# A change to a kernel

A Trainium2 kernel in Tile. Each change is traced through the code before it is run; then its result is given, and at the end why.

## The inputs

From the reference program:

~~~python
D_MODEL = 1024
BATCH = 1
SEQ = 2048
DEPTH = 2
N_MIXERS = 2
N_ATTN_LAYERS = (DEPTH + 1) // 2
N_POOL_LAYERS = DEPTH // 2
N_HEADS = 16
QK_NOPE_DIM = 64
QK_ROPE_DIM = 32
V_HEAD_DIM = 64
Q_LORA_RANK = 256
KV_LORA_RANK = 128
ROPE_THETA = 10000.0
Q_BLOCK = 128
POOL_WINDOWS = (2, 4, 8, 16)
N_POOL_GROUPS = 4
POOL_GROUP_DIM = D_MODEL // N_POOL_GROUPS
N_EXPERT_GROUPS = 8
EXPERTS_PER_GROUP = 8
N_EXPERTS = N_EXPERT_GROUPS * EXPERTS_PER_GROUP
TOP_K_IN_GROUP = 2
D_EXPERT = 256
EXPERT_BLOCK = 128
DEEPNORM_ALPHA = (2 * DEPTH) ** 0.25
DEEPNORM_BETA = (8 * DEPTH) ** -0.25
LN_EPS = 1e-5
RMS_EPS = 1e-6
kernel_name = 'mla_pool_hier_moe_deepnorm'
_drawn_inputs = setup_inputs
def setup_inputs(seed: int = 0) -> dict:
    key = jax.random.key(seed)
    ks = jax.random.split(key, 24)
    f32 = jnp.float32
    nrm = lambda k, shape, s: jax.random.normal(k, shape, f32) * s
    LAT = Q_LORA_RANK + KV_LORA_RANK + QK_ROPE_DIM
    return {
        'x': jax.random.normal(ks[0], (BATCH, SEQ, D_MODEL), f32),
        'positions': (jnp.arange(SEQ, dtype=jnp.int32)[None, :]
                      + jax.random.randint(ks[1], (BATCH, 1), 0, 4096, dtype=jnp.int32)),
        'ln_g': 1.0 + nrm(ks[2], (DEPTH, 2, D_MODEL), 0.02),
        'ln_b': nrm(ks[3], (DEPTH, 2, D_MODEL), 0.02),
        'mla_w_in': nrm(ks[4], (N_ATTN_LAYERS, D_MODEL, LAT), D_MODEL ** -0.5),
        'mla_q_norm': 1.0 + nrm(ks[5], (N_ATTN_LAYERS, Q_LORA_RANK), 0.02),
        'mla_w_uq': nrm(ks[6], (N_ATTN_LAYERS, Q_LORA_RANK, N_HEADS * (QK_NOPE_DIM + QK_ROPE_DIM)), Q_LORA_RANK ** -0.5),
        'mla_kv_norm': 1.0 + nrm(ks[7], (N_ATTN_LAYERS, KV_LORA_RANK), 0.02),
        'mla_w_ukv': nrm(ks[8], (N_ATTN_LAYERS, KV_LORA_RANK, N_HEADS * (QK_NOPE_DIM + V_HEAD_DIM)), KV_LORA_RANK ** -0.5),
        'mla_w_o': nrm(ks[9], (N_ATTN_LAYERS, N_HEADS * V_HEAD_DIM, D_MODEL), (N_HEADS * V_HEAD_DIM) ** -0.5 * DEEPNORM_BETA),
        'pool_w': nrm(ks[10], (N_POOL_LAYERS, N_POOL_GROUPS, POOL_GROUP_DIM, POOL_GROUP_DIM), POOL_GROUP_DIM ** -0.5 * DEEPNORM_BETA),
        'pool_b': nrm(ks[11], (N_POOL_LAYERS, D_MODEL), 0.02),
        'pool_scale': 1.0 + nrm(ks[12], (N_POOL_LAYERS, D_MODEL), 0.1),
        'moe_w_grp': nrm(ks[13], (DEPTH, D_MODEL, N_EXPERT_GROUPS), D_MODEL ** -0.5),
        'moe_b_grp': nrm(ks[14], (DEPTH, N_EXPERT_GROUPS), 0.01),
        'moe_w_exp': nrm(ks[15], (DEPTH, D_MODEL, N_EXPERTS), D_MODEL ** -0.5),
        'moe_b_exp': nrm(ks[16], (DEPTH, N_EXPERTS), 0.01),
        'moe_w1': nrm(ks[17], (DEPTH, N_EXPERTS, D_MODEL, D_EXPERT), D_MODEL ** -0.5),
        'moe_w3': nrm(ks[18], (DEPTH, N_EXPERTS, D_MODEL, D_EXPERT), D_MODEL ** -0.5),
        'moe_w2': nrm(ks[19], (DEPTH, N_EXPERTS, D_EXPERT, D_MODEL), D_EXPERT ** -0.5 * DEEPNORM_BETA),
    }
def setup_inputs(seed=0):
    import zlib
    import numpy as np
    out = dict(_drawn_inputs(seed))
    spreads = {}
    factors = {'mla_q_norm': 8.0,
     'mla_kv_norm': 8.0,
     'pool_b': 3.723,
     'moe_b_grp': 7.327,
     'moe_b_exp': 26.989}
    for name, (base, spread) in spreads.items():
        noise = np.random.default_rng([zlib.crc32(name.encode()), seed]).standard_normal(out[name].shape)
        drawn = base * np.exp(spread * noise) if base else spread * noise
        out[name] = __import__('jax').numpy.asarray(drawn.astype(out[name].dtype))
    for name, factor in factors.items():
        out[name] = (out[name] * factor).astype(out[name].dtype)
    return out
~~~

## The kernel

This version passes the check below. Parts that the changes do not touch are left out, as marked.

~~~python
import math
from contextlib import ExitStack
import numpy as np
import concourse.bass as bass
import concourse.tile as tile
from concourse import mybir
F32 = mybir.dt.float32
F32R = mybir.dt.float32r
BF16 = mybir.dt.bfloat16
I32 = mybir.dt.int32
U32 = mybir.dt.uint32
AF = mybir.ActivationFunctionType
ALU = mybir.AluOpType
AX = mybir.AxisListType
PSUM = bass.MemoryType.PSUM
DRAM = bass.MemoryType.DRAM
P = 128
S = 2048
D = 1024
NT = S // P
ND = D // P
NE = 64
NP = NE // 2
HP = P // 2
NFLEX = 3
# ... lines 26 to 31 stand in the diff
NF = F // P
EMPTY = 1.0e6
H = 16
DN = 64
DR = 32
DV = 64
QL = 256
KL = 128
LAT = QL + KL + DR
DQ = DN + DR
TB = 512
NB = S // TB
SCALE = DQ ** -0.5
# ... lines 45 to 49 left out
class Consts:
    pass
def make_consts(tc, pool):
    nc = tc.nc
    c = Consts()
    c.ident = pool.tile([P, P], F32, name="ident")
    nc.gpsimd.memset(c.ident, 1.0)
    nc.gpsimd.affine_select(c.ident, c.ident, pattern=[[-1, P]], compare_op=ALU.is_equal, fill=0.0,
                            base=0, channel_multiplier=1)
    c.ones = pool.tile([P, P], F32, name="ones")
    nc.gpsimd.memset(c.ones, 1.0)
# ... lines 61 to 63 left out
    nc.gpsimd.affine_select(c.trib, c.onesb, pattern=[[1, P]], compare_op=ALU.is_gt, fill=0.0,
                            base=0, channel_multiplier=-1)
    c.triinc = pool.tile([P, P], F32, name="triinc")
    nc.gpsimd.affine_select(c.triinc, c.ones, pattern=[[1, P]], compare_op=ALU.is_ge, fill=0.0,
                            base=0, channel_multiplier=-1)
    c.fold = pool.tile([P, P], F32, name="fold")
    nc.gpsimd.affine_select(c.fold[:, 0:HP], c.ones[:, 0:HP], pattern=[[-1, HP]], compare_op=ALU.is_equal, fill=0.0,
                            base=0, channel_multiplier=1)
    nc.gpsimd.affine_select(c.fold[:, HP:], c.ones[:, HP:], pattern=[[1, HP]], compare_op=ALU.is_equal, fill=0.0,
                            base=HP + 1 - P - HP, channel_multiplier=1)
    c.iotai = pool.tile([P, P], I32, name="iotai")
    nc.gpsimd.iota(c.iotai, pattern=[[1, P]], base=0, channel_multiplier=0)
# ... lines 76 to 78 left out
    nc.gpsimd.iota(c.toki, pattern=[[P, NT]], base=1, channel_multiplier=1)
# ... lines 80 to 95 left out
    for _ in range(n):
        yield
def split(nc, hi, lo, src, lo_engine=None):
    nc.scalar.copy(hi, src)
    (lo_engine or nc.vector).tensor_tensor(lo, src, hi.bitcast(F32), op=ALU.subtract)
# ... lines 101 to 111 left out
def rope_tables(tc, pool, w, positions, invf, rsign):
    nc = tc.nc
    g, v = nc.gpsimd, nc.vector
    cos_all = pool.tile([P, S], F32, name="cos")
    sin_all = pool.tile([P, S], F32, name="sin")
    fr = pool.tile([P, 2], F32, name="fr")
    nc.scalar.dma_start(fr[:, 0:1], invf)
    nc.scalar.dma_start(fr[:, 1:2], rsign)
    def block(b):
        sl = slice(b * TB, (b + 1) * TB)
        cos, sin = cos_all[:, sl], sin_all[:, sl]
        pi = w.tile([P, TB], I32, name="posi", bufs=1)
        nc.scalar.dma_start(pi, positions[sl].partition_broadcast(P))
        ang = w.tile([P, TB], F32, name="ang", bufs=1)
        g.tensor_scalar(ang, pi, fr[:, 0:1], 0.0, op0=ALU.mult, op1=ALU.add)
        k = w.tile([P, TB], F32, name="turns", bufs=1)
        magic = 12582912.0
        g.tensor_scalar(k, ang, 1.0 / TWO_PI, magic, op0=ALU.mult, op1=ALU.add)
        g.tensor_scalar(k, k, -magic, 1.0, op0=ALU.add, op1=ALU.mult)
        yield
        c1 = 6.28125
        c2 = float(np.float32(round((TWO_PI - c1) * 2 ** 21) / 2 ** 21))
        c3 = TWO_PI - c1 - c2
        for cc in (c1, c2, c3):
            v.scalar_tensor_tensor(ang, k, -cc, ang, op0=ALU.mult, op1=ALU.add)
        yield
        v.tensor_scalar(k, ang, PI_LO, -PI_LO, op0=ALU.min, op1=ALU.max)
        v.tensor_scalar(cos, ang, math.pi / 2, None, op0=ALU.add)
        v.tensor_scalar(ang, cos, math.pi, -TWO_PI, op0=ALU.is_gt, op1=ALU.mult)
        g.tensor_tensor(ang, cos, ang, op=ALU.add)
        yield
        v.tensor_scalar(ang, ang, PI_LO, -PI_LO, op0=ALU.min, op1=ALU.max)
        yield
        nc.scalar.activation(sin, k, AF.Sin)
        nc.scalar.activation(cos, ang, AF.Sin)
        yield
# ... lines 148 to 161 stand in the diff
            nc.sync.dma_start(xr[t], I["xT"][:, t * P:t * P + 256].rearrange("(k p) t -> p k t", p=P))
        def wtiles(pool, shape, nm):
            return [pool.tile(shape, F32R, name=nm + s, bufs=1) for s in "HL"]
        def wsplit(wt, ap, lo_engine=None, width=1024):
            for i in range(wt[0].shape[1]):
                for j in range(0, wt[0].shape[2], width):
                    n = min(width, wt[0].shape[2] - j)
                    raw = pa.tile([P, 1024], F32, name="wraw", bufs=3)
                    nc.sync.dma_start(raw[:, :n], ap[i * P:(i + 1) * P, j:j + n])
                    yield
                    split(nc, wt[0][:, i, j:j + n], wt[1][:, i, j:j + n], raw[:, :n], lo_engine)
        win = wtiles(pa, [P, ND, LAT], "win")
        wuq = wtiles(p1, [P, QL // P, H * DQ], "wuq")
        wkv = wtiles(p1, [P, 1, H * (DN + DV)], "wkv")
# ... lines 176 to 182 stand in the diff
            if t % 2 == 0 and t not in xr:
                load_x(t)
            yield from wait_stages(4)
            xH = pa.tile([P, ND, P], F32R, name="xH")
            xL = pa.tile([P, ND, P], F32R, name="xL")
            src = xr[t - t % 2][:, :, (t % 2) * P:(t % 2 + 1) * P]
            for h in range(2):
                hs = slice(4 * h, 4 * h + 4)
                split(nc, xH[:, hs], xL[:, hs], src[:, hs])
                yield
            pl = psa.tile([P, LAT], F32, name="pl")
            for k in range(ND):
                for n, (a, w) in enumerate(((xH, win[0]), (xL, win[0]), (xH, win[1]))):
                    nc.tensor.matmul(pl, a[:, k, :], w[:, k, :], start=(k == 0 and n == 0), stop=(k == ND - 1 and n == 2))
                if k % 2:
                    yield
            sq = pa.tile([P, QL], F32, name="sq", bufs=1)
            ss = pa.tile([P, 2], F32, name="ss")
            nc.scalar.activation(sq, pl[:, 0:QL], AF.Square, accum_out=ss[:, 0:1])
            nc.scalar.activation(sq[:, 0:KL], pl[:, QL:QL + KL], AF.Square, accum_out=ss[:, 1:2])
            yield
            rs = pa.tile([P, 2], F32, name="rs")
            for i, n in enumerate((QL, KL)):
                nc.vector.tensor_scalar(rs[:, i:i + 1], ss[:, i:i + 1], 1.0 / n, RMS_EPS, op0=ALU.mult, op1=ALU.add)
                rsqrt(nc, pa, rs[:, i:i + 1])
            yield
            ln = pa.tile([P, LAT], F32, name="ln")
            nc.vector.tensor_scalar(ln[:, QL:QL + KL], pl[:, QL:QL + KL], rs[:, 1:2], None, op0=ALU.mult)
            nc.vector.tensor_copy(ln[:, QL + KL:], pl[:, QL + KL:])
            nc.scalar.activation(ln[:, 0:QL], pl[:, 0:QL], AF.Copy, scale=rs[:, 0:1])
            yield
            if tt == 0:
                cc[b] = (p2.tile([P, 3, TB], F32R, name="cH"), p2.tile([P, 3, TB], F32R, name="cL"),
                         p2.tile([DR, TB], F32, name="kr", bufs=1))
            cH, cL, kr = cc[b]
            pc = psa.tile([P, 4, P], F32, name="pc")
            for i in range(3):
                nc.tensor.transpose(pc[:, i, :], ln[:, i * P:(i + 1) * P], c.ident)
            nc.tensor.transpose(pc[:DR, 3, :], ln[:, QL + KL:], c.ident)
            yield
            sl = slice(tt * P, (tt + 1) * P)
            for i in range(3):
                nc.scalar.activation(cH[:, i, sl], pc[:, i, :], AF.Copy, scale=gq[:, i:i + 1])
# ... lines 226 to 230 left out
        def proj(b, col, w, ks, c0):
            cH, cL, kr = cc[b]
            pt = ps.tile([P, TB], F32, name="pt", bufs=4)
# ... lines 234 to 260 left out
        def key(b, tb, i):
            pt = proj(b, i, wkv, 1, 2)
            yield
            yield from halves(pt, K[:, 2 * i:2 * i + 2, :, tb].rearrange("s h d t -> (h d) s t"))
        def query(b, tb, i):
            pt = proj(b, i, wuq, 2, 0)
            yield
            yield from halves(pt, QN[:, 2 * i:2 * i + 2, :, tb].rearrange("s h d t -> (h d) s t"))
        def query_rope(b, tb, i):
            pt = proj(b, H // 2 + i, wuq, 2, 0)
            yield
            y = p2.tile([P, TB], F32, name="qy")
            yield from rope(y, pt, P, tb)
            yield from halves(y, QR[:, 4 * i:4 * i + 4, :, tb].rearrange("s h d t -> (h d) s t"))
        def value(b, tb, tt):
            cH, cL, kr = cc[b]
            v = p2.tile([P, H * DV], F32, name="v")
            sl = slice(tt * P, (tt + 1) * P)
            pvs = []
            for j in range(2):
                pv = ps.tile([P, TB], F32, name="pt", bufs=4)
                pvs.append(pv)
                cs = slice(H * DN + j * TB, H * DN + (j + 1) * TB)
                for n, (a, w) in enumerate(((cH, wkv[0]), (cL, wkv[0]), (cH, wkv[1]))):
                    nc.tensor.matmul(pv, a[:, 2, sl], w[:, 0, cs], start=(n == 0), stop=(n == 2))
            yield
            nc.scalar.copy(v[:, 0:TB], pvs[0])
            nc.vector.tensor_copy(v[:, TB:], pvs[1])
            t0 = b * TB + tt * P
            nc.sync.dma_start(V[t0:t0 + P, :], v)
        def jobs(b):
            tb = slice(b * TB, (b + 1) * TB)
            a = (b, tb)
# ... lines 294 to 300 left out
        def at(slot, g):
            starts.setdefault(slot, []).append(g)
        load_x(0)
        at(0, wsplit(win, I["w_in"]))
        for t in range(4):
            at(4 + 4 * t, latents(t))
        at(10, wsplit(wkv, I["w_ukv"]))
        at(14, wsplit(wuq, I["w_uq"]))
        base = 4 + 4 * 3 + 17
        per = 27
        for b in range(NB):
            at(max(0, base + b * per - 10), rope_block(b))
            for i, j in enumerate(jobs(b)):
                at(base + b * per + i, j)
# ... lines 315 to 320 stand in the diff
        nc = tc.nc
        self.tc, self.nc, self.c = tc, nc, c
        self.work, self.psum = work, psum
        self.wr = pool.tile([P, ND, NG + NE], F32, name="wr")
        nc.sync.dma_start(self.wr[:, :, 0:NG], w_grp.rearrange("(k p) g -> p k g", p=P))
        nc.sync.dma_start(self.wr[:, :, NG:], w_exp.rearrange("(k p) g -> p k g", p=P))
        self.br = pool.tile([P, NG + NE], F32, name="br")
        nc.scalar.dma_start(self.br[:, 0:NG], b_grp.partition_broadcast(P))
        nc.scalar.dma_start(self.br[:, NG:], b_exp.partition_broadcast(P))
        self.ohsum = pool.tile([P, NE], BF16, name=f"ohsum{tag}")
        nc.gpsimd.memset(self.ohsum, 0.0)
        self.exp_ = pool.tile([P, NT, 2], F32, name=f"rexp{tag}")
        self.pos = pool.tile([P, NT, 2], F32, name=f"rpos{tag}")
        self.val = pool.tile([P, NT, 2, 2], F32, name=f"rval{tag}")
        for k in range(2):
            nc.gpsimd.tensor_scalar(self.val[:, :, k, 0], c.tok1, 1.0, float(k * S), op0=ALU.mult, op1=ALU.add)
        self.ptab = psum1.tile([P, 2, NE], F32, name="ptab")
    def tile(self, t, xT):
        nc, c, w = self.nc, self.c, self.work
        pl = self.psum.tile([P, NG + NE], F32, name="plog")
        for k in range(ND):
            nc.tensor.matmul(pl, xT(k), self.wr[:, k, :], start=(k == 0), stop=(k == ND - 1))
        yield
        lg = w.tile([P, NG + NE], F32, name="lg", bufs=4)
        nc.vector.tensor_tensor(lg, pl, self.br, op=ALU.add)
# ... lines 346 to 357 left out
        nc.scalar.activation(ge, lg[:, 0:NG], AF.Exp, bias=ngm, accum_out=gs)
        yield
        tmp = w.tile([P, NJ, NG], F32, name="esel", bufs=4)
        nc.vector.tensor_tensor(tmp, lg[:, NG:].rearrange("p (g j) -> p j g", g=NG),
                                goh.unsqueeze(1).broadcast_to([P, NJ, NG]), op=ALU.mult)
        es = w.tile([P, NJ], F32, name="es", bufs=4)
        nc.vector.tensor_reduce(es, tmp, axis=AX.X, op=ALU.add)
# ... lines 365 to 378 left out
        ps = w.tile([P, 1], F32, name="ps", bufs=4)
        nc.scalar.activation(pe, em[:, 0:2], AF.Exp, bias=nem, accum_out=ps)
        den = w.tile([P, 1], F32, name="den", bufs=4)
        nc.vector.tensor_tensor(den, ps, gs, op=ALU.mult)
# ... lines 383 to 397 left out
        nc.vector.tensor_tensor(rk, oh, pr.unsqueeze(1).broadcast_to([P, 2, NE]), op=ALU.mult)
        nc.vector.tensor_reduce(self.pos[:, t, :], rk, axis=AX.X, op=ALU.add)
        yield
        for k in range(2):
# ... lines 402 to 404 left out
            nc.vector.tensor_tensor(ov, oh[:, k, :].unsqueeze(1).broadcast_to([P, 2, NE]),
                                    self.val[:, t, k, :].unsqueeze(2).broadcast_to([P, 2, NE]), op=ALU.mult)
            nc.tensor.matmul(self.ptab, ohp, ov, start=(t == 0 and k == 0), stop=(t == NT - 1 and k == 1))
    def finish(self, pool, tag):
        nc, c, w = self.nc, self.c, self.work
        tab = w.tile([P, 2, NE], F32, name="ftab", bufs=1)
        nc.vector.tensor_copy(tab, self.ptab)
        pf = self.psum.tile([P, 2, NP], F32, name="plog")
        nc.tensor.matmul(pf, c.fold, tab[:, :, NP:], start=True, stop=True)
        fb = w.tile([P, 2, NP], F32, name="ffb", bufs=1)
        nc.vector.tensor_copy(fb, pf)
        sh, own = slice(HP, P), slice(0, HP)
        for v in range(2):
            nc.vector.scalar_tensor_tensor(fb[sh, v, :], tab[sh, 0, 0:NP], 0.5, fb[sh, v, :], op0=ALU.is_lt, op1=ALU.mult)
        self.gate = pool.tile([P, NE], F32, name=f"gate{tag}")
        nc.vector.tensor_copy(self.gate[:, 0:NP], tab[:, 1, 0:NP])
        nc.vector.tensor_copy(self.gate[own, NP:], fb[sh, 1, :])
        nc.vector.tensor_copy(self.gate[sh, NP:], fb[own, 1, :])
        val = w.tile([P, 2, NP], F32, name="fval", bufs=1)
        nc.gpsimd.memset(val, 0.0)
        nc.vector.tensor_copy(val[own, 0, :], tab[own, 0, 0:NP])
        nc.vector.tensor_tensor(val[sh, 0, :], tab[sh, 0, 0:NP], fb[sh, 0, :], op=ALU.add)
        nc.vector.tensor_copy(val[own, 1, :], fb[own, 0, :])
        self.isrc, self.idst = slot_rows(nc, w, pool, val.rearrange("p a b -> p (a b)"), NE, tag)
def slot_rows(nc, w, pool, val, n, tag):
# ... lines 430 to 432 left out
    nc.vector.tensor_scalar(em, v, 0.5, EMPTY, op0=ALU.is_lt, op1=ALU.mult)
    d = w.tile([P, n], F32, name="srd", bufs=1)
    nc.vector.scalar_tensor_tensor(d, v, -1.0, em, op0=ALU.add, op1=ALU.add)
    hi = w.tile([P, n], F32, name="srh", bufs=1)
    nc.vector.tensor_scalar(hi, d, S - 0.5, float(-S), op0=ALU.is_gt, op1=ALU.mult)
    s = w.tile([P, n], F32, name="srs", bufs=1)
    nc.vector.tensor_tensor(s, d, hi, op=ALU.add)
    idst = pool.tile([P, n], I32, name=f"idst{tag}")
    nc.vector.tensor_copy(idst, d)
# ... lines 442 to 605 stand in the diff
        nc.vector.tensor_scalar(nm, total[:, 0:1], total[:, 1:2], -1.0 / D, op0=ALU.add, op1=ALU.mult)
    else:
        nc.vector.tensor_scalar(nm, total, -1.0 / D, None, op0=ALU.mult)
    yield
    sq = w.tile([P, D], BF16, name="lnsq", bufs=1)
    rs = w.tile([P, 1], F32, name="lnrs", bufs=4)
    nc.scalar.activation(sq, z, AF.Square, bias=nm, accum_out=rs)
    yield
    nc.vector.tensor_scalar(rs, rs, 1.0 / D, LN_EPS, op0=ALU.mult, op1=ALU.add)
    rsqrt(nc, w, rs)
    nb = w.tile([P, 1], F32, name="lnnb", bufs=4)
    nc.vector.tensor_tensor(nb, nm, rs, op=ALU.mult)
    yield
    nc.scalar.activation(z, z, AF.Identity, bias=nb, scale=rs)
class Norm:
    def __init__(self, tc, pool, work, g, b, tag):
        nc = tc.nc
        self.nc, self.work = nc, work
        self.g = pool.tile([P, D], F32, name=f"lng{tag}")
        self.b = pool.tile([P, D], F32, name=f"lnb{tag}")
        nc.scalar.dma_start(self.g, g.partition_broadcast(P))
        nc.scalar.dma_start(self.b, b.partition_broadcast(P))
    def __call__(self, dst, z, total):
        nc = self.nc
        yield from normalize(nc, self.work, z, total)
# ... lines 631 to 634 left out
def transposed(nc, c, ps, work, x, out):
    xT = work.tile([P, ND, P], F32, name="rxT")
    out.append(xT)
    for half in range(2):
        pt = ps.tile([P, 4, P], F32, name="rpt", bufs=2)
        for j in range(4):
            k = half * 4 + j
            nc.tensor.transpose(pt[:, j, :], x[:, k * P:(k + 1) * P], c.ident)
        yield
        nc.scalar.copy(xT[:, half * 4:half * 4 + 4, :], pt)
class OutWeights:
    def __init__(self, tc, I, pool):
        self.nc, self.w_o = tc.nc, I["w_o"]
        self.parts = [self.pair(pool, k) for k in range(NWO)]
# ... lines 649 to 651 left out
    def fill(self, k, raw):
        self.nc.sync.dma_start(raw, self.w_o[k * P:(k + 1) * P, :])
        split(self.nc, *self.parts[k], raw)
def output_projection(tc, c, I, wo, OT, X1, rt_pool, prefetch):
    nc = tc.nc
    with ExitStack() as ctx:
        p1 = ctx.enter_context(tc.tile_pool(name="op1", bufs=1, reuse_waits="tile"))
        ps = ctx.enter_context(tc.tile_pool(name="op_ps", bufs=2, space=PSUM, reuse_waits="tile"))
        ps1 = ctx.enter_context(tc.tile_pool(name="op_ps1", bufs=1, space=PSUM, reuse_waits="tile"))
        w = ctx.enter_context(tc.tile_pool(name="op2", bufs=2, reuse_waits="tile"))
        for k in range(NWO, ND):
            wo.parts.append(wo.pair(p1, k))
            wo.fill(k, w.tile([P, D], F32, name="z", bufs=4))
        rt = Router(tc, c, rt_pool, w, ps, ps1, I["w_grp"][0], I["b_grp"][0], I["w_exp"][0], I["b_exp"][0], "0")
        norm = Norm(tc, p1, w, I["ln_g"][0, 0], I["ln_b"][0, 0], "00")
        def token_tile(t):
# ... lines 668 to 692 left out
            yield from rt.tile(t, lambda k: xT[0][:, k, :])
# ... lines 694 to 712 left out
class PoolMixer:
    def __init__(self, tc, c, I, pool):
        self.tc, self.c, self.I = tc, c, I
        self.band = [pool.tile([P, 4, P], F32, name=f"band{i}") for i in range(3)]
        self.pw = pool.tile([P, 4, 2, F], F32, name="pw")
        self.ag = pool.tile([P, D], F32, name="ag")
        self.gcol = pool.tile([P, ND], F32, name="gcol")
        self.cpair = pool.tile([P, D], F32R, name="cpair")
        self.csel = pool.tile([P, P], F32R, name="csel")
    def build(self, row, square):
        nc, c, I = self.tc.nc, self.c, self.I
# ... lines 724 to 728 left out
        for g, win in enumerate((2, 4, 8, 16)):
            yield
            first, same, before = (b[:, g, :] for b in self.band)
            nc.gpsimd.affine_select(same, c.ones, pattern=[[1, P]], compare_op=ALU.is_ge, fill=0.0,
                                    base=0, channel_multiplier=-1)
            nc.gpsimd.affine_select(same, same, pattern=[[-1, P]], compare_op=ALU.is_gt, fill=0.0,
                                    base=win, channel_multiplier=1)
# ... lines 736 to 742 left out
            nc.gpsimd.affine_select(before, before, pattern=[[-1, P]], compare_op=ALU.is_gt, fill=0.0,
                                    base=win - P, channel_multiplier=1)
# ... lines 745 to 764 left out
def pool_layer(tc, c, I, mixer, X1, Y, X3, rt_pool, prefetch):
    nc = tc.nc
    with ExitStack() as ctx:
        p1 = ctx.enter_context(tc.tile_pool(name="pl1", bufs=1, reuse_waits="tile"))
        ps = ctx.enter_context(tc.tile_pool(name="pl_ps", bufs=2, space=PSUM, reuse_waits="tile"))
        ps1 = ctx.enter_context(tc.tile_pool(name="pl_ps1", bufs=1, space=PSUM, reuse_waits="tile"))
        w = ctx.enter_context(tc.tile_pool(name="pl2", bufs=2, reuse_waits="tile"))
# ... lines 772 to 774 left out
        def token_tile(t):
# ... lines 776 to 785 left out
            for half in range(2):
                pt = ps1.tile([P, 4, P], F32, name="rpt", bufs=2)
                for j in range(4):
                    k = half * 4 + j
                    ks = slice(k * P, (k + 1) * P)
# ... lines 791 to 828 left out
class Moe:
    def __init__(self, tc, c, X, Y, w1, w3, w2, wpool, tag):
        self.tc, self.nc, self.c = tc, tc.nc, c
        self.X, self.Y = X, Y
        self.w1, self.w3, self.w2 = w1, w3, w2
        self.wpool, self.tag = wpool, tag
        self.ahead = 3
        self.w, self.scat = {}, []
# ... lines 837 to 868 left out
            pt = self.psum.tile([P, 4, P], F32, name="pt", bufs=2)
# ... lines 870 to 876 left out
        pt = self.psum.tile([P, ND, HP], F32, name="ptb", bufs=1)
# ... lines 878 to 896 left out
    def turn_h(self, h, which=0):
        nc = self.nc
        pt = self.psum.tile([P, NF, P], F32, name="pt2", bufs=1)
# ... lines 900 to 913 left out
            py = self.psum.tile([P, 512], F32, name="py", bufs=2)
# ... lines 915 to 926 left out
    def main(self, rt, pool, psum, aside=None):
# ... lines 928 to 939 left out
        for i in range(NE + 1):
            p, side = i // 2, i % 2
# ... lines 942 to 970 left out
    def counts(self):
# ... lines 972 to 991 left out
        nc.vector.tensor_reduce(ov, cmp, axis=AX.X, op=ALU.add)
# ... lines 993 to 997 left out
        member, after = col("member", NE), col("after", NE)
        nc.vector.tensor_scalar(member, c.iota[:NE, 0:NE], cum[:, 0:1], None, op0=ALU.is_ge)
        nc.vector.tensor_scalar(after, c.iota[:NE, 0:NE], cum[:, 1:2], None, op0=ALU.is_ge)
        nc.vector.tensor_tensor(member, member, after, op=ALU.subtract)
# ... lines 1002 to 1028 left out
    def table(self, expert, first, tag):
# ... lines 1030 to 1032 left out
        vs = pool.tile([P, NT * 2, 2], F32, name="vs", bufs=1)
# ... lines 1034 to 1037 left out
        pt = self.psum.tile([P, NF, P], F32, name="pt2", bufs=1)
# ... lines 1039 to 1048 left out
    def overflow(self):
# ... lines 1050 to 1052 left out
        with tc.If(n > 0):
# ... lines 1054 to 1058 left out
            for j in range(NFLEX + 1):
                if j < NFLEX:
                    h = self.up(xT.pop(j), 0, w[j][0], self.flex[j][0])
# ... lines 1062 to 1064 left out
                if j > 0:
                    self.scatter(self.down(hT.pop(j - 1), w[j - 1][1]), self.flex[j - 1][2])
# ... lines 1067 to 1069 left out
        with tc.For_i(0, n):
# ... lines 1071 to 1074 left out
            nc.vector.tensor_tensor(jm, self.bl, joh.unsqueeze(1).broadcast_to([P, 2, NE]), op=ALU.mult)
            eb = pool.tile([P, 2], F32, name="eb", bufs=1)
            nc.vector.tensor_reduce(eb, jm, axis=AX.X, op=ALU.add)
# ... lines 1078 to 1085 left out
def program(tc, I, out):
    nc = tc.nc
    with ExitStack() as ctx:
        dp = ctx.enter_context(tc.tile_pool(name="dram", bufs=1, space=DRAM))
        cp = ctx.enter_context(tc.tile_pool(name="consts", bufs=1, reuse_waits="tile"))
        X1 = dp.tile([S, D], F32, name="X1")
        X3 = dp.tile([S, D], F32, name="X3")
        Y = [dp.tile([2 * S, D], F32, name=f"Y{i}") for i in range(2)]
        QN = dp.tile([2, H, DN, S], F32, name="QN")
        QR = dp.tile([2, H, DR, S], F32, name="QR")
        K = dp.tile([2, H, DN, S], F32, name="K")
        KR = dp.tile([2, DR, S], F32, name="KR")
        V = dp.tile([S, H * DV], F32, name="V")
# ... lines 1099 to 1109 stand in the diff
            with tc.tile_pool(name="mp", bufs=2, reuse_waits="tile") as mp, tc.tile_pool(name="mps", bufs=2, space=PSUM, reuse_waits="tile") as mps:
                aside = mixer and mixer.build(lambda: mp.tile([P, D], F32, name="y", bufs=2),
                                              lambda: mp.tile([P, P], F32, name="ohv", bufs=2))
                moe[i].main(rt, mp, mps, aside)
                moe[i].overflow()
        rt = output_projection(tc, c, I, wo, OT, X1, rp, moe[0].prefetch())
        wos.close()
        with tc.tile_pool(name="mix", bufs=1, reuse_waits="tile") as mix:
            mixer = PoolMixer(tc, c, I, mix)
            experts(0, rt, mixer)
            rt = pool_layer(tc, c, I, mixer, X1, Y[0], X3, rp, moe[1].prefetch())
        experts(1, rt)
        with tc.tile_pool(name="fin1", bufs=1, reuse_waits="tile") as p1, tc.tile_pool(name="fin2", bufs=3, reuse_waits="tile") as w:
            norm = Norm(tc, p1, w, I["ln_g"][1, 1], I["ln_b"][1, 1], "11")
            def token_tile(t):
                sl = slice(t * P, (t + 1) * P)
                z = []
                yield from residual(nc, w, X3, Y[1], sl, z)
                o = w.tile([P, D], F32, name="fo")
                yield from norm(o, *z)
                nc.sync.dma_start(out[sl, :], o)
            run_slots({t: [token_tile(t)] for t in range(NT)})
def kernel(**inputs):
    import concourse.bacc as bacc
    from concourse.bass_utils import run_bass_kernel_spmd
    a = {k: np.asarray(v) for k, v in inputs.items()}
    w_in = a["mla_w_in"][0]
    w_uq = a["mla_w_uq"][0].reshape(QL, H, DQ)
    w_ukv = a["mla_w_ukv"][0].reshape(KL, H, DN + DV)
    rot = w_uq[:, :, DN:]
    freq = np.power(np.float32(10000.0), -np.arange(0, DR, 2, dtype=np.float32) / np.float32(DR))
    arrays = {
        "xT": a["x"][0].T,
        "x": a["x"][0],
        "positions": a["positions"][0],
        "invf": np.tile(freq, P // (DR // 2))[:, None],
        "rsign": np.tile(np.repeat(np.float32([-1, 1]), DR // 2), P // DR)[:, None],
        "w_in": w_in,
        "w_uq": np.concatenate([w_uq[:, :, :DN].reshape(QL, -1), rot.reshape(QL, -1)], axis=1),
        "w_ukv": np.concatenate([w_ukv[:, :, :DN].reshape(KL, -1), w_ukv[:, :, DN:].reshape(KL, -1)], axis=1),
# ... lines 1150 to 1167 left out
    I = {k[3:-5]: nc.dram_tensor(k, v.shape, mybir.dt.from_np(v.dtype), kind="ExternalInput").ap()
# ... lines 1169 to 1174 left out
~~~

## The check

Each version is built for the chip and then run in the instruction-level simulator with its race detector on. The run must end, and the outputs must be finite and agree with the reference within bounds. A version can fail by a data race, a semaphore race, a deadlock, NaN or inf, wrong values, a read of memory that it has not written, or a refusal by the build. The simulator fills memory that was never written with NaN and refuses most reads of bytes that still belong to an earlier tile. Tile gives a tile its slot at its first write; tiles of one tag take their slots in the order in which the code first writes them, while other ready work may be reordered; a deadlock over slots is found when the kernel is built. The race detector takes semaphore waits and drains, with what follows from them, as order. Queue order serves between TensorE's matmuls and transposes, except in the row-tile case below; on another engine it does not order a compute instruction's write after an earlier compute instruction's read, whatever the distance. It also counts as data races, when nothing orders them, two engines on one PSUM bank and 32-partition quadrant, reads included; two matmuls from different row tiles of one tiling mode into one bank and quadrant; and two Pool instructions in which different Q7 cores both read or both write the same 16 partitions, the cores being counted from each operand's start partition. A wait on an engine's compute instruction covers its earlier compute instructions. Most reads of SBUF or PSUM bytes last written under another tensor's name are refused, padding included.

## Change 1, to the kernel above

~~~diff
--- before.py
+++ after.py
@@ -26,6 +26,7 @@
 FLEX_AT = (12, 24, 36)
 FAR = 8192
 NWO = 5
+LATE = 2
 NG = 8
 NJ = 8
 F = 256
@@ -148,14 +149,14 @@
         g.tensor_scalar(sin, sin, fr[:, 1:2], 0.0, op0=ALU.mult, op1=ALU.add)
     return cos_all, sin_all, block
 SWAP = [(i + DR // 2) % DR for i in range(DR)]
-def projections(tc, c, I, QN, QR, K, KR, V):
+def projections(tc, c, I, QN, QR, K, KR, V, after):
     nc = tc.nc
-    with ExitStack() as ctx:
-        pa = ctx.enter_context(tc.tile_pool(name="pj0", bufs=2, reuse_waits="tile"))
-        p1 = ctx.enter_context(tc.tile_pool(name="pj1", bufs=1, reuse_waits="tile"))
-        p2 = ctx.enter_context(tc.tile_pool(name="pj2", bufs=2, reuse_waits="tile"))
-        psa = ctx.enter_context(tc.tile_pool(name="pj_ps0", bufs=2, space=PSUM, reuse_waits="tile"))
-        ps = ctx.enter_context(tc.tile_pool(name="pj_ps", bufs=2, space=PSUM, reuse_waits="tile"))
+    with ExitStack() as ctx, ExitStack() as ctxa:
+        pa = ctxa.enter_context(tc.tile_pool(name="pj0", bufs=2, reuse_waits="tile"))
+        psa = ctxa.enter_context(tc.tile_pool(name="pj_ps0", bufs=2, space=PSUM, reuse_waits="tile"))
+        p1 = ctx.enter_context(tc.tile_pool(name="pj1", bufs=1, side="right", reuse_waits="tile"))
+        p2 = ctx.enter_context(tc.tile_pool(name="pj2", bufs=2, side="right", reuse_waits="tile"))
+        ps = ctx.enter_context(tc.tile_pool(name="pj_ps", bufs=2, side="right", space=PSUM, reuse_waits="tile"))
         xr = {}
         def load_x(t):
             xr[t] = pa.tile([P, ND, 256], F32, name="xr")
@@ -176,7 +177,7 @@
         gq = p1.tile([P, 3], F32, name="gq")
         nc.scalar.dma_start(gq[:, 0:2], I["q_norm"].rearrange("(k p) -> p k", p=P))
         nc.scalar.dma_start(gq[:, 2:3], I["kv_norm"].rearrange("(k p) -> p k", p=P))
-        cos, sin, rope_block = rope_tables(tc, p1, p2, I["positions"], I["invf"], I["rsign"])
+        cos, sin, rope_block = rope_tables(tc, p1, pa, I["positions"], I["invf"], I["rsign"])
         cc = {}
         def latents(t):
             b, tt = divmod(t, TB // P)
@@ -315,6 +316,12 @@
             if b + 1 < NB:
                 for i in range(4):
                     at(base + b * per - 11 + 7 * i, latents(4 * b + 4 + i))
+        def behind():
+            ctxa.close()
+            for i, _ in enumerate(after()):
+                if i % 2:
+                    yield
+        at(base + 3 * per + LATE, behind())
         run_slots(starts)
 class Router:
     def __init__(self, tc, c, pool, work, psum, psum1, w_grp, b_grp, w_exp, b_exp, tag):
@@ -442,164 +449,187 @@
     isrc = pool.tile([P, n], I32, name=f"isrc{tag}")
     nc.vector.tensor_copy(isrc, s)
     return isrc, idst
-def attention(tc, c, QN, QR, K, KR, V, M, OT, wo):
-    nc = tc.nc
-    with ExitStack() as ctx:
-        p0 = ctx.enter_context(tc.tile_pool(name="at0", bufs=1, reuse_waits="tile"))
-        pq = ctx.enter_context(tc.tile_pool(name="atq", bufs=2, reuse_waits="tile"))
-        p1 = ctx.enter_context(tc.tile_pool(name="at1", bufs=1, reuse_waits="tile"))
-        p2 = ctx.enter_context(tc.tile_pool(name="at2", bufs=2, reuse_waits="tile"))
-        psm = ctx.enter_context(tc.tile_pool(name="at_psm", bufs=2, space=PSUM, reuse_waits="tile"))
-        pso = ctx.enter_context(tc.tile_pool(name="at_pso", bufs=2, space=PSUM, reuse_waits="tile"))
-        ps = ctx.enter_context(tc.tile_pool(name="at_ps", bufs=2, space=PSUM, reuse_waits="tile"))
-        identb = p0.tile([P, P], BF16, name="identb")
-        nc.vector.tensor_copy(identb, c.ident)
-        maskb = p0.tile([P, P], BF16, name="maskb")
-        nc.gpsimd.memset(maskb, 0.0)
-        nc.gpsimd.affine_select(maskb, maskb, pattern=[[-1, P]], compare_op=ALU.is_ge, fill=-1.0e30,
+class Attention:
+    def __init__(self, tc, c, QN, QR, K, KR, V, M, OT):
+        self.tc, self.nc, self.c = tc, tc.nc, c
+        self.QN, self.QR, self.K, self.KR, self.V, self.M, self.OT = QN, QR, K, KR, V, M, OT
+        self.kt, self.vs, self.qs, self.live = {}, {}, {}, {}
+        self.ready, self.loaded = set(), set()
+        self.order = [(hp, b) for hp in range(H // 2) for b in range(NB)]
+        self.ctx = ExitStack()
+        self.maxima_of_all = self.all_maxima()
+    def pool(self, name, bufs, **kw):
+        return self.ctx.enter_context(self.tc.tile_pool(name=name, bufs=bufs, reuse_waits="tile", **kw))
+    def begin(self):
+        nc, c = self.nc, self.c
+        self.p0 = p0 = self.pool("at0", 1)
+        self.pq = self.pool("atq", 2)
+        self.psm = self.pool("at_psm", 2, space=PSUM)
+        self.identb = p0.tile([P, P], BF16, name="identb")
+        nc.vector.tensor_copy(self.identb, c.ident)
+        self.maskb = p0.tile([P, P], BF16, name="maskb")
+        nc.gpsimd.memset(self.maskb, 0.0)
+        nc.gpsimd.affine_select(self.maskb, self.maskb, pattern=[[-1, P]], compare_op=ALU.is_ge, fill=-1.0e30,
                                 base=0, channel_multiplier=1)
-        maskt = p0.tile([P, P], BF16, name="maskt")
-        nc.gpsimd.memset(maskt, 0.0)
-        nc.gpsimd.affine_select(maskt, maskt, pattern=[[1, P]], compare_op=ALU.is_ge, fill=-1.0e30,
+        self.maskt = p0.tile([P, P], BF16, name="maskt")
+        nc.gpsimd.memset(self.maskt, 0.0)
+        nc.gpsimd.affine_select(self.maskt, self.maskt, pattern=[[1, P]], compare_op=ALU.is_ge, fill=-1.0e30,
                                 base=0, channel_multiplier=-1)
-        kt = [(p0, p1)[i // 2].tile([DQ + 1, 2, S], F32R, name=f"k{i}") for i in range(4)]
-        for i in range(4):
-            nc.vector.memset(kt[i][DQ:DQ + 1, 0].bitcast(F32), 1.0)
-        vs, qs, ready = {}, {}, set()
-        def load_pair(hp, b):
-            tb = slice(b * TB, (b + 1) * TB)
-            if b == 0:
-                vs[hp] = pq.tile([P, NT, P], F32, name="vt")
-            for h in (2 * hp, 2 * hp + 1):
-                nc.sync.dma_start(kt[h % 4][0:DN, :, tb].bitcast(F32), K[:, h, :, tb].rearrange("s d t -> d s t"))
-                if h < 4:
-                    nc.sync.dma_start(kt[h][DN:DQ, :, tb].bitcast(F32), KR[:, :, tb].rearrange("s d t -> d s t"))
-            nc.sync.dma_start(vs[hp][:, 4 * b:4 * b + 4, :],
-                              V[tb, hp * P:(hp + 1) * P].rearrange("(t p) d -> p t d", p=P))
-        def load_queries(hp, b):
-            tb = slice(b * TB, (b + 1) * TB)
-            q = pq.tile([DQ + 1, 2, 2, TB], F32R, name="q", bufs=4)
-            qs[hp, b] = q
+        self.new_keys(p0, 0, 1)
+        self.load_queries(0, 0)
+        for b in range(NB - 1):
+            self.load_pair(0, b)
+            yield
+            for _ in range(8 * (b + 1) + 1):
+                next(self.maxima_of_all)
+                yield
+    def new_keys(self, pool, *heads):
+        for h in heads:
+            self.kt[h] = pool.tile([DQ + 1, 2, S], F32R, name=f"k{h}")
+            self.nc.vector.memset(self.kt[h][DQ:DQ + 1, 0].bitcast(F32), 1.0)
+    def load_pair(self, hp, b):
+        nc = self.nc
+        tb = slice(b * TB, (b + 1) * TB)
+        self.loaded.add((hp, b))
+        if b == 0:
+            self.vs[hp] = self.pq.tile([P, NT, P], F32, name="vt")
+        for h in (2 * hp, 2 * hp + 1):
+            kt = self.kt[h % 4]
+            nc.sync.dma_start(kt[0:DN, :, tb].bitcast(F32), self.K[:, h, :, tb].rearrange("s d t -> d s t"))
+            if h < 4:
+                nc.sync.dma_start(kt[DN:DQ, :, tb].bitcast(F32), self.KR[:, :, tb].rearrange("s d t -> d s t"))
+        nc.sync.dma_start(self.vs[hp][:, 4 * b:4 * b + 4, :],
+                          self.V[tb, hp * P:(hp + 1) * P].rearrange("(t p) d -> p t d", p=P))
+    def load_queries(self, hp, b):
+        nc = self.nc
+        tb = slice(b * TB, (b + 1) * TB)
+        self.qs[hp, b] = q = self.pq.tile([DQ + 1, 2, 2, TB], F32R, name="q", bufs=4)
+        for j in range(2):
+            nc.sync.dma_start(q[0:DN, j].bitcast(F32), self.QN[:, 2 * hp + j, :, tb].rearrange("s d t -> d s t"))
+            nc.sync.dma_start(q[DN:DQ, j].bitcast(F32), self.QR[:, 2 * hp + j, :, tb].rearrange("s d t -> d s t"))
+    def maxima(self, hp, b):
+        nc = self.nc
+        assert (hp, b) in self.loaded
+        q = self.qs[hp, b]
+        mx = self.pq.tile([P, 2, 4, 4], F32, name="mx")
+        if b < 3:
+            nc.gpsimd.memset(mx, -3.0e38)
+        for tt in range(4):
             for j in range(2):
-                nc.sync.dma_start(q[0:DN, j].bitcast(F32), QN[:, 2 * hp + j, :, tb].rearrange("s d t -> d s t"))
-                nc.sync.dma_start(q[DN:DQ, j].bitcast(F32), QR[:, 2 * hp + j, :, tb].rearrange("s d t -> d s t"))
-        def maxima(hp, b):
-            q = qs[hp, b]
-            mx = pq.tile([P, 2, 4, 4], F32, name="mx")
-            if b < 3:
-                nc.gpsimd.memset(mx, -3.0e38)
-            for tt in range(4):
-                for j in range(2):
-                    kh = kt[(2 * hp + j) % 4]
-                    for ch in range(b + 1):
-                        n = TB if ch < b else (tt + 1) * P
-                        pm = psm.tile([P, TB], F32, name="pm", bufs=2)
-                        diag = ch == b
-                        nm = max(n, 2 * P)
-                        nc.tensor.matmul(pm[:, :nm], q[0:DQ, j, 0, tt * P:(tt + 1) * P],
-                                         kh[0:DQ, 0, ch * TB:ch * TB + nm], start=True, stop=not diag)
-                        if diag:
-                            nc.tensor.matmul(pm[:, n - P:n], identb, maskb, start=False, stop=True)
-                        nc.vector.tensor_reduce(mx[:, j, tt, ch:ch + 1], pm[:, :n], axis=AX.X, op=ALU.max)
-                        yield
-            mc = pq.tile([P, 2, 4], F32, name="mc")
-            nc.vector.tensor_reduce(mc, mx, axis=AX.X, op=ALU.max)
-            yield
-            pt = psm.tile([P, TB], F32, name="pm", bufs=2)
-            nc.tensor.transpose(pt[:8, :P], mc.rearrange("p j t -> p (j t)"), c.ident)
-            mr = pq.tile([8, P], F32R, name="mr")
-            nc.vector.tensor_scalar(mr, pt[:8, :P], -1.0, None, op0=ALU.mult)
-            nc.sync.dma_start(M[hp, b], mr.bitcast(F32))
-            ready.add((hp, b))
+                kh = self.kt[(2 * hp + j) % 4]
+                for ch in range(b + 1):
+                    n = TB if ch < b else (tt + 1) * P
+                    pm = self.psm.tile([P, TB], F32, name="pm", bufs=2)
+                    diag = ch == b
+                    nm = max(n, 2 * P)
+                    nc.tensor.matmul(pm[:, :nm], q[0:DQ, j, 0, tt * P:(tt + 1) * P],
+                                     kh[0:DQ, 0, ch * TB:ch * TB + nm], start=True, stop=not diag)
+                    if diag:
+                        nc.tensor.matmul(pm[:, n - P:n], self.identb, self.maskb, start=False, stop=True)
+                    nc.vector.tensor_reduce(mx[:, j, tt, ch:ch + 1], pm[:, :n], axis=AX.X, op=ALU.max)
+                    yield
+        mc = self.pq.tile([P, 2, 4], F32, name="mc")
+        nc.vector.tensor_reduce(mc, mx, axis=AX.X, op=ALU.max)
+        yield
+        pt = self.psm.tile([P, TB], F32, name="pm", bufs=2)
+        nc.tensor.transpose(pt[:8, :P], mc.rearrange("p j t -> p (j t)"), self.c.ident)
+        mr = self.pq.tile([8, P], F32R, name="mr")
+        nc.vector.tensor_scalar(mr, pt[:8, :P], -1.0, None, op0=ALU.mult)
+        nc.sync.dma_start(self.M[hp, b], mr.bitcast(F32))
+        self.ready.add((hp, b))
+        for j in range(2):
+            nc.sync.dma_start(q[DQ:DQ + 1, j, 0, :].bitcast(F32),
+                              self.M[hp, b, 4 * j:4 * j + 4].rearrange("t p -> (t p)").unsqueeze(0))
+    def all_maxima(self):
+        for i, x in enumerate(self.order):
+            if 0 < i + 1 < len(self.order) and self.order[i + 1] != (0, NB - 1):
+                self.load_queries(*self.order[i + 1])
+            yield from self.maxima(*x)
+    def finish(self, hp, b, po, acc):
+        nc = self.nc
+        yield
+        pl = self.ps.tile([P, TB], F32, name="sc", bufs=4)
+        for j in range(2):
+            nc.tensor.matmul(pl[j * DV:(j + 1) * DV, :], self.c.ones[:, 0:DV], acc[:, j], start=True, stop=True)
+        yield
+        rl = self.p2.tile([P, TB], F32, name="rl", bufs=1)
+        nc.vector.reciprocal(rl, pl)
+        yield
+        o = self.p2.tile([P, TB], F32, name="o", bufs=1)
+        nc.vector.tensor_tensor(o, po, rl, op=ALU.mult)
+        yield
+        t = self.p2.tile([P, 2, TB], F32R, name="ot")
+        split(nc, t[:, 0], t[:, 1], o, nc.gpsimd)
+        yield
+        queue = nc.scalar if (hp, b) == self.order[-1] else nc.sync
+        queue.dma_start(self.OT[:, hp * P:(hp + 1) * P, b * TB:(b + 1) * TB].rearrange("s d t -> d s t"), t.bitcast(F32))
+    def scores(self, hp, b, k):
+        nc = self.nc
+        q = self.qs[hp, b]
+        d = k - 4 * b
+        c0 = max(d, 0) * P
+        cm = min(c0, TB - 2 * P)
+        ks = slice(k * P, (k + 1) * P)
+        pe = self.p2.tile([P, 2, TB], F32, name="pe", bufs=4)
+        for j in range(2):
+            kk = self.kt[(2 * hp + j) % 4]
+            sc = self.ps.tile([P, TB], F32, name="sc", bufs=4)
+            nc.tensor.matmul(sc[:, cm:], kk[0:DQ, 0, ks], q[0:DQ, j, 1, cm:], start=True, stop=False)
+            nc.tensor.matmul(sc[:, cm:], kk[0:DQ, 1, ks], q[0:DQ, j, 0, cm:], start=False, stop=False)
+            nc.tensor.matmul(sc[:, cm:], kk[0:DQ + 1, 0, ks], q[0:DQ + 1, j, 0, cm:], start=False, stop=d < 0)
+            if d >= 0:
+                nc.tensor.matmul(sc[:, c0:c0 + P], self.identb, self.maskt, start=False, stop=True)
+            nc.scalar.activation(pe[:, j, c0:], sc[:, c0:], AF.Exp, scale=SCALE)
+        return pe, c0
+    def apply(self, hp, b, k, pe, c0):
+        nc = self.nc
+        if k == 0:
+            self.live[hp, b] = (self.pso.tile([P, TB], F32, name="po", bufs=2),
+                                self.p2.tile([P, 2, TB], F32, name="acc"))
+        po, acc = self.live[hp, b]
+        last = k == 4 * b + 3
+        for j in range(2):
+            nc.tensor.matmul(po[j * DV:(j + 1) * DV, c0:], self.vs[hp][:, k, j * DV:(j + 1) * DV], pe[:, j, c0:],
+                             start=(k == 0), stop=last)
+        if k == 0:
+            nc.gpsimd.tensor_scalar(acc, pe, 1.0, 0.0, op0=ALU.mult, op1=ALU.add)
+        else:
             for j in range(2):
-                nc.sync.dma_start(q[DQ:DQ + 1, j, 0, :].bitcast(F32),
-                                  M[hp, b, 4 * j:4 * j + 4].rearrange("t p -> (t p)").unsqueeze(0))
-        def finish(hp, b, po, acc):
-            yield
-            pl = ps.tile([P, TB], F32, name="sc", bufs=4)
-            for j in range(2):
-                nc.tensor.matmul(pl[j * DV:(j + 1) * DV, :], c.ones[:, 0:DV], acc[:, j], start=True, stop=True)
-            yield
-            rl = p2.tile([P, TB], F32, name="rl", bufs=1)
-            nc.vector.reciprocal(rl, pl)
-            yield
-            o = p2.tile([P, TB], F32, name="o", bufs=1)
-            nc.vector.tensor_tensor(o, po, rl, op=ALU.mult)
-            yield
-            t = p2.tile([P, 2, TB], F32R, name="ot")
-            split(nc, t[:, 0], t[:, 1], o, nc.gpsimd)
-            yield
-            last = (hp, b) == (H // 2 - 1, NB - 1)
-            (nc.scalar if last else nc.sync).dma_start(OT[:, hp * P:(hp + 1) * P, b * TB:(b + 1) * TB].rearrange("s d t -> d s t"), t.bitcast(F32))
-        steps = [(hp, b, k) for hp in range(H // 2) for b in range(NB) for k in range(4 * b + 4)]
-        live = {}
-        def scores(hp, b, k):
-            q = qs[hp, b]
-            d = k - 4 * b
-            c0 = max(d, 0) * P
-            cm = min(c0, TB - 2 * P)
-            ks = slice(k * P, (k + 1) * P)
-            pe = p2.tile([P, 2, TB], F32, name="pe", bufs=4)
-            for j in range(2):
-                kk = kt[(2 * hp + j) % 4]
-                sc = ps.tile([P, TB], F32, name="sc", bufs=4)
-                nc.tensor.matmul(sc[:, cm:], kk[0:DQ, 0, ks], q[0:DQ, j, 1, cm:], start=True, stop=False)
-                nc.tensor.matmul(sc[:, cm:], kk[0:DQ, 1, ks], q[0:DQ, j, 0, cm:], start=False, stop=False)
-                nc.tensor.matmul(sc[:, cm:], kk[0:DQ + 1, 0, ks], q[0:DQ + 1, j, 0, cm:], start=False, stop=d < 0)
-                if d >= 0:
-                    nc.tensor.matmul(sc[:, c0:c0 + P], identb, maskt, start=False, stop=True)
-                nc.scalar.activation(pe[:, j, c0:], sc[:, c0:], AF.Exp, scale=SCALE)
-            return pe, c0
-        def apply(hp, b, k, pe, c0):
-            if k == 0:
-                live[hp, b] = pso.tile([P, TB], F32, name="po", bufs=2), p2.tile([P, 2, TB], F32, name="acc")
-            po, acc = live[hp, b]
-            last = k == 4 * b + 3
-            for j in range(2):
-                nc.tensor.matmul(po[j * DV:(j + 1) * DV, c0:], vs[hp][:, k, j * DV:(j + 1) * DV], pe[:, j, c0:],
-                                 start=(k == 0), stop=last)
-            if k == 0:
-                nc.gpsimd.tensor_scalar(acc, pe, 1.0, 0.0, op0=ALU.mult, op1=ALU.add)
-            else:
-                for j in range(2):
-                    e = nc.vector if (2 * k + j) % 3 == 0 else nc.gpsimd
-                    e.tensor_tensor(acc[:, j, c0:], acc[:, j, c0:], pe[:, j, c0:], op=ALU.add)
-            return finish(hp, b, *live.pop((hp, b))) if last else None
-        order = [(hp, b) for hp in range(H // 2) for b in range(NB)]
-        def all_maxima():
-            for i, x in enumerate(order):
-                if i + 1 < len(order):
-                    load_queries(*order[i + 1])
-                yield from maxima(*x)
-        mg = all_maxima()
-        load_queries(0, 0)
-        for b in range(NB):
-            load_pair(0, b)
-        for _ in range(40):
-            next(mg)
+                e = nc.vector if (2 * k + j) % 3 == 0 else nc.gpsimd
+                e.tensor_tensor(acc[:, j, c0:], acc[:, j, c0:], pe[:, j, c0:], op=ALU.add)
+        return self.finish(hp, b, *self.live.pop((hp, b))) if last else None
+    def run(self, wo):
+        self.load_queries(0, NB - 1)
+        self.load_pair(0, NB - 1)
+        p1 = self.pool("at1", 1)
+        self.p2 = self.pool("at2", 2)
+        self.pso = self.pool("at_pso", 2, space=PSUM)
+        self.ps = self.pool("at_ps", 2, space=PSUM)
+        self.new_keys(p1, 2, 3)
+        steps = [(hp, b, k) for hp, b in self.order for k in range(4 * b + 4)]
         pending, active = [], []
         for i, (hp, b, k) in enumerate(steps):
             if i % 40 == 0 and 2 <= i // 40 < 2 + NWO:
-                raw = p2.tile([P, 2, TB], F32R, name="ot").bitcast(F32)
+                raw = self.p2.tile([P, 2, TB], F32R, name="ot").bitcast(F32)
                 wo.fill(i // 40 - 2, raw.rearrange("p a b -> p (a b)"))
             if k == 0 and hp + 1 < H // 2:
-                load_pair(hp + 1, b)
-            while (hp, b) not in ready:
-                next(mg)
-            pe, c0 = scores(hp, b, k)
-            for _ in range(9 * (i + 1) // 4 - 9 * i // 4):
-                next(mg, None)
+                self.load_pair(hp + 1, b)
+            while (hp, b) not in self.ready:
+                next(self.maxima_of_all)
+            pe, c0 = self.scores(hp, b, k)
+            for _ in range(21 * (i + 1) // 10 - 21 * i // 10):
+                next(self.maxima_of_all, None)
             for g in list(active):
                 if next(g, g) is g:
                     active.remove(g)
             pending.append((hp, b, k, pe, c0))
             if len(pending) > 1:
-                g = apply(*pending.pop(0))
+                g = self.apply(*pending.pop(0))
                 if g:
                     active.append(g)
-        g = apply(*pending.pop(0))
-        for _ in g:
+        for _ in self.apply(*pending.pop(0)):
             pass
+        self.ctx.close()
 def normalize(nc, w, z, total):
     nm = w.tile([P, 1], F32, name="lnnm", bufs=4)
     if total.shape[1] == 2:
@@ -1099,11 +1129,12 @@
         M = dp.tile([H // 2, NB, 8, P], F32, name="M")
         OT = dp.tile([2, H * DV, S], F32, name="OT")
         c = make_consts(tc, cp)
-        projections(tc, c, I, QN, QR, K, KR, V)
         rp = ctx.enter_context(tc.tile_pool(name="rt", bufs=1, reuse_waits="tile"))
+        attn = Attention(tc, c, QN, QR, K, KR, V, M, OT)
+        projections(tc, c, I, QN, QR, K, KR, V, attn.begin)
         wos = ctx.enter_context(ExitStack())
         wo = OutWeights(tc, I, wos.enter_context(tc.tile_pool(name="wo", bufs=1, side="right", reuse_waits="tile")))
-        attention(tc, c, QN, QR, K, KR, V, M, OT, wo)
+        attn.run(wo)
         wp = ctx.enter_context(tc.tile_pool(name="wp", bufs=3, reuse_waits="tile"))
         moe = [Moe(tc, c, X, Y[i], I["w1"][i], I["w3"][i], I["w2"][i], wp, str(i)) for i, X in enumerate((X1, X3))]
         def experts(i, rt, mixer=None):
~~~

### Trace

1. The diff, hunk by hunk.
 - `LATE = 2` is new.
 - `projections` takes `after`. Pools `pj0` and `pj_ps0` move to `ctxa` on the left; `pj1`, `pj2`, `pj_ps` go to `side="right"`.
 - `rope_tables` takes `pa`, so tags posi, ang, turns leave `pj2`.
 - `behind()` closes `ctxa` at slot `base + 3 * per + LATE` and then drives `attn.begin`.
 - `attention` becomes a class. `begin` opens at0, atq, at_psm, makes k0/k1, loads blocks 0 to 2 and traces three maxima groups. `run` loads block 3, opens the other pools, makes k2/k3 and steps at 21/10 maxima per step.
 - `program` opens `rt` before the projections.

2. Is any `pj0` or `pj_ps0` user still being traced when `ctxa.close()` runs? `base = 4 + 12 + 17 = 33`, `per = 27`, so `behind` starts at slot 33+81+2 = 116. The last latents is b=2, i=3: 33+54-11+21 = 97. Its printed yields are 4 (`wait_stages`), 2 (halves), 4 (odd k), then 1 each after the squares, rs, ln and transposes: 14, so its tail is near slot 111 or a few later if lines 226 to 230 yield. `rope_block(3)` starts at 33+81-10 = 104 and has 5 printed yields, ending at 109. `wsplit(wuq)` starts at 14 with 2 x 2 pieces. All end below 116, given one advance per slot; `run_slots` is left out.

3. Pool order. Left SBUF: consts, rt, pj0; closing pj0 pops the top. at0 and atq then go on the left while pj1 and pj2 sit on the right. `projections` leaves with `ctxa` already empty, then pops ps, p2, p1 on the right. `wo` opens right. `run` adds at1 and at2 above atq, and `self.ctx.close()` pops all of them before `wp` opens. The order is last in, first out on each side.

4. PSUM. pl and pc with 2 buffers each use 4 banks, pt with bufs=4 uses 4: eight. After the close, pm uses 2 beside pt's 4: six. In `run`, pm 2, po 2, sc 4: eight. No total exceeds 8, and pt's banks are not pm's because they are opposite sides.

5. SBUF during the overlap, per partition. at0: k0 and k1 at 2*2048*4 = 16384 each, plus three 256 B tiles, 33536. atq: vt 2 x 8192, q 4 x 8192, mx 256, mc 64, mr 1024, 50496. Sum 84032. pj0, which leaves: xr 16384, xH and xL 16384, wraw 12288, win 26624, sq 1024, ln 3328, posi/ang/turns 6144: 82176 plus small tiles. So the left side grows by under 2 KiB, and `rt` (wr 2304, br 288, small tables for two tags) is now also counted. The right side shows cos/sin 16384, wuq 24576, wkv 16384, cH/cL 24576, kr 2048, qy 4096, v 8192: 96256. With about 9 KiB of consts and rt this is near 190000 of roughly 208 KiB (212992). The temporaries of `rope` and `halves` are in lines left out, so the total cannot be formed; the growth is small. In `run` the same tiles as before stand together.

6. Are K, QN, QR, KR, V written in the trace before `begin` reads them? `behind` passes two `begin` yields per slot. `load_queries(0, 0)` and `load_pair(0, 0)` are at slot 116; block 0's jobs started from slot 33. The first `next` loads queries (0,1), block 1, jobs starting from 60. `maxima(0,0)` yields 8+1 = 9, exactly the 9 calls, so yield index 10 is `load_pair(0, 1)`, slot 121. Index 11 runs the tail of (0,0) and `load_queries(0, 2)`, also slot 121.
 Block 2's jobs start at 87+i. The printed job kinds suggest 8 keys, 8 queries, 4 rope queries, 4 values and perhaps one KR job, so the last starts about 111. Heads 0 and 1 need only query i=0 and query_rope i=0. A start at 111 leaves 10 slots to finish. The job order is left out, but this is adequate for any order of such short generators.

7. `load_pair(0, 2)`: 17 calls cover `maxima(0,1)`, indices 11 to 27, so it is index 28, slot 130. V's four token tiles of block 2 were traced by then. Index 29 enters `maxima(0,2)`; the test `self.order[i + 1] != (0, NB - 1)` skips queries (0,3). Its 25 yields are indices 29 to 53, ending at slot 142. Nothing of block 3 is read inside `begin`; `run` makes both loads after `projections` has returned.

8. The row `q[DQ:DQ + 1, j, 0, :]` is the one scores read with `kk[0:DQ + 1]`. Is it written first? (0,0) and (0,1) got theirs in `begin`. (0,2)'s tail comes at the first `next` in step 0. (0,3) is ready after 33 more yields. Its scores begin at step 24, and `while (hp, b) not in self.ready` closes the question for every group.
 The ones row `kt[DQ:DQ + 1, 0]` comes from `new_keys`: heads 0 and 1 in `begin`, 2 and 3 before the first `load_pair(1, 0)`.

9. Is a key block read before it is loaded? Maxima (1,0) starts at call 85. `run` begins at 51 calls, and step i brings the total to 51 + 21(i+1)//10: 84 at step 15, 86 at step 16. `load_pair(1, 0)` is at step 0. Group (1,3) starts near call 136, step 40, its load at step 24. Group (2,0) starts near call 169, step 56, its load at step 40. The pace 84 per 40 steps equals 9+17+25+33 = 84, so the lead stays constant; the assertion holds to the end. Overwriting k0 at step 40 follows all scores of pair 0, traced by step 39.

10. Tag q has 4 slots. Queries (1,0) are traced in step 0, while scores (0,0,1..3), readers of the slot wanted, are traced later. Could this cycle? Those scores need q(0,0), k0, k1, pe and sc, none of which hangs on q(1,0); it is first read by maxima at step 16. Queries (1,2) are traced about step 20, their slot free after step 23, first read about step 28. Queries (1,3) are traced about step 28, slot free after step 39, first read about step 40. Queries (2,0) are traced about step 40, slot free after step 43, first read about step 56. At every turn the last reader of the old slot precedes the first dependent use, so no cycle forms. vt has two slots; `load_pair(2, 0)` at step 40 precedes the pending apply of (0,3,15), which needs only the old vt, pe, po and acc, all of which already hold their slots.

11. Do the maxima matmuls stay in loaded, written bytes? For n=128, `nm = 256` reads columns ch*512 to +256 of the loaded block, and the reduction takes `pm[:, :n]`. For b<3 `mx` is memset. For b=3 all four chunks are written. The operands and engines are unchanged: DMA touches SBUF and DRAM, Pool only `mx`, masks, acc, pe, `o` and its split parts, all in SBUF.

12. Weighing. No fault was reached. The riskiest new access is `load_queries(0, 2)` and `load_pair(0, 2)` reading DRAM while projections are still traced; the offsets `at(base + 3 * per + LATE, behind())` and `if i % 2: yield` place them at slots 121 and 130, behind block 2. The remaining doubts are SBUF space with unseen temporaries and an unseen late user of `pa`. The forecast is a pass.

Verdict before the run: it passes the check (chance of passing: 79 in 100).

### Result

The version passed the check.

## Why change 1 passed

A near version produced NaN or inf:

~~~text
NonfiniteError: dt.float32@sc_10254_set:[[512, 128], [1, 512]]_acted has 1 nonfinite elements, 0.00152587890625%
~~~

From that version to this one:

~~~diff
--- before.py
+++ after.py
@@ -454,5 +454,6 @@
         self.tc, self.nc, self.c = tc, tc.nc, c
         self.QN, self.QR, self.K, self.KR, self.V, self.M, self.OT = QN, QR, K, KR, V, M, OT
-        self.kt, self.vs, self.qs, self.ready, self.live = {}, {}, {}, set(), {}
+        self.kt, self.vs, self.qs, self.live = {}, {}, {}, {}
+        self.ready, self.loaded = set(), set()
         self.order = [(hp, b) for hp in range(H // 2) for b in range(NB)]
         self.ctx = ExitStack()
@@ -490,4 +491,5 @@
         nc = self.nc
         tb = slice(b * TB, (b + 1) * TB)
+        self.loaded.add((hp, b))
         if b == 0:
             self.vs[hp] = self.pq.tile([P, NT, P], F32, name="vt")
@@ -508,4 +510,5 @@
     def maxima(self, hp, b):
         nc = self.nc
+        assert (hp, b) in self.loaded
         q = self.qs[hp, b]
         mx = self.pq.tile([P, 2, 4, 4], F32, name="mx")
@@ -615,5 +618,5 @@
                 next(self.maxima_of_all)
             pe, c0 = self.scores(hp, b, k)
-            for _ in range(9 * (i + 1) // 4 - 9 * i // 4):
+            for _ in range(21 * (i + 1) // 10 - 21 * i // 10):
                 next(self.maxima_of_all, None)
             for g in list(active):
~~~

The easiest place to break is the lead of the maxima over the key loads. `kt` is overwritten in place by `load_pair`, so a maxima group traced before its load reads the keys of two pairs earlier. These are written bytes of the same tile, so nothing is refused.

A pair takes 9+17+25+33 = 84 calls and 40 steps. `begin` has already made 51 calls. `load_pair(7, 0)` stands at step 240, and maxima (7,0) starts at call 589. With `range(21 * (i + 1) // 10 - 21 * i // 10)` the calls before that load are 51+504 = 555, and the lead never grows.

The near version's `range(9 * (i + 1) // 4 - 9 * i // 4)` makes 90 calls per pair: 51+540 = 591. Maxima (7,0) therefore reads keys of heads 10 and 11. A maximum that is too small likely lets `AF.Exp` overflow, with the norm weights scaled by 8. The message fits: one nonfinite element of 128 x 512 in an activated `sc`.

The old kernel had the same 9/4 pace, but its `for _ in range(40)` gave 40+540 = 580. `assert (hp, b) in self.loaded`, fed by `self.loaded.add((hp, b))`, now stops such a trace. The deciding rule comes from the code: program order of in-place writes and reads.

On a chip. No chip run of this version is shown, and a pass in the simulator leaves that open.

The trace in hindsight. The forecast was right. Step 9 decided it: it recounted 84 calls per 40 steps, found the lead constant, and so closed the fault that the near version had. Step 12 named the DRAM reads during the projections as riskiest, while the near version broke on the pace that step 9 had closed. Steps 2 and 6 rested on left-out lines (`run_slots`, the job list, the end of `latents`), and step 5 could not form its total. The pass settles the doubts about space, late users of `pa` and the block-2 reads.

To carry over. When a change gives a paced producer a head start, add that start to the pace and compare with the load steps at the last pair too. A surplus of 6 calls per pair passed every early pair and failed only at pair 7.
